# A change to a kernel

A Trainium2 kernel in raw Bass. Each change is traced through the code before it is run; then its result is given, and at the end why.

## The inputs

From the reference program:

~~~python
D_MODEL = 1024
BATCH = 1
SEQ = 128
DEPTH = 1
DEC_BATCH = 1
DEC_SEQ = 512
PAST_LEN = 128
GRID_W = 64
POS_BASE = 10000.0
N_DIR = 2
CONV_W = 4
LN_EPS = 1e-5
RMS_EPS = 1e-6
H_A = 4
DK_A = 128
DV_A = 128
QK_A = H_A * DK_A
W_A = H_A * DV_A
QKV_A = 2 * QK_A + W_A
CHUNK_A = 64
W_B = 512
NB_B = 4
BW_B = W_B // NB_B
LRU_C = 8.0
H_C = 4
DK_C = 128
DV_C = 128
QK_C = H_C * DK_C
W_C = H_C * DV_C
CHUNK_C = 64
N_GROUPS = 4
E_PER_GROUP = 8
N_EXPERTS = N_GROUPS * E_PER_GROUP
TOP_K = 2
D_EXPERT = 256
DN_ALPHA = (2 * DEPTH) ** 0.25
DN_BETA = (8 * DEPTH) ** -0.25
IN_SIZES = (QKV_A, W_B, W_A, N_DIR * H_A, N_DIR * H_A, W_B, QK_C, QK_C, W_C, W_C, N_DIR * H_C, N_DIR * H_C, 3 * D_MODEL)
N_IN = sum(IN_SIZES)
kernel_name = 'hybrid_bidir_deltanet_rglru_mlstm_hmoe_step'
~~~

The reference program's inputs, by name, type and shape:

~~~text
x_prompt: float32 [1, 128, 1024]
x_sample: float32 [1, 512, 1024]
state_delta: float32 [1, 1, 2, 4, 128, 128]
state_lru: float32 [1, 1, 2, 512]
state_mlstm_C: float32 [1, 1, 2, 4, 128, 128]
state_mlstm_n: float32 [1, 1, 2, 4, 128]
state_mlstm_m: float32 [1, 1, 2, 4]
c: float32 [1, 1024]
c_ctx: float32 [1024]
w_mod: float32 [1, 1024, 6144]
b_mod: float32 [1, 6144]
w_in: float32 [1, 1024, 8224]
conv_a: float32 [1, 4, 1536]
delta_a_log: float32 [1, 2, 4]
delta_dt_bias: float32 [1, 2, 4]
delta_norm: float32 [1, 128]
conv_b_w: float32 [1, 4, 512]
conv_b_b: float32 [1, 512]
lru_wa: float32 [1, 2, 4, 128, 128]
lru_ba: float32 [1, 2, 512]
lru_wx: float32 [1, 2, 4, 128, 128]
lru_bx: float32 [1, 2, 512]
lru_lambda: float32 [1, 2, 512]
mlstm_bi: float32 [1, 2, 4]
mlstm_bf: float32 [1, 2, 4]
mlstm_norm: float32 [1, 512]
w_pa: float32 [1, 512, 1024]
w_pb: float32 [1, 512, 1024]
w_pc: float32 [1, 512, 1024]
w_out: float32 [1, 1024, 1024]
ln1_g: float32 [1, 1024]
ln1_b: float32 [1, 1024]
ln2_g: float32 [1, 1024]
ln2_b: float32 [1, 1024]
w_rg: float32 [1, 1024, 4]
b_rg: float32 [1, 4]
w_re: float32 [1, 1024, 32]
b_re: float32 [1, 32]
w_e1: float32 [1, 32, 1024, 256]
w_e3: float32 [1, 32, 1024, 256]
w_e2: float32 [1, 32, 256, 1024]
~~~

## The kernel

This version passes the check below. Parts that the changes do not touch are left out, as marked.

~~~python
import math
import concourse.bass as bass
from concourse import mybir
F32 = mybir.dt.float32
I32 = mybir.dt.int32
ALU = mybir.AluOpType
ACT = mybir.ActivationFunctionType
AX = mybir.AxisListType.X
P = 128
D = 1024
KD = D // P
T_CTX, T_LAT = 128, 512
T = T_CTX + T_LAT
NT = T // P
H = 4
HD = 128
LN_EPS, RMS_EPS = 1e-5, 1e-6
ALPHA = 2.0 ** 0.25
NG, EPG = 4, 8
# ... lines 20 to 25 left out
C_ID, C_TRI, C_ONE, C_NEG, C_SU, C_IOTA, C_COL = 0, 128, 384, 512, 768, 896, 1536
# ... lines 27 to 31 left out
V_BMOD, V_CONVA, V_CONVB, V_CONVBB, V_BA, V_BX, V_LAM, V_DN, V_MN, V_SLRU, V_SN = 0, 48, 96, 112, 116, 124, 132, 140, 141, 145, 153
N_VEC = 161
R_ALOG, R_DT, R_BI, R_BF, R_M, R_BRG, R_BRE = 0, 8, 16, 24, 32, 40, 44
N_ROW = 76
RING = 2
# ... lines 37 to 43 left out
class Steps:
    def __init__(self, nc, name, labels):
        self.sem = nc.alloc_semaphore(name)
        self.at = {x: n + 1 for n, x in enumerate(labels)}
        self.n, self.count = 0, len(labels)
        assert len(self.at) == len(labels), name
    def step(self, *label):
        self.n += 1
        assert self.at[label] == self.n, (label, self.at[label], self.n)
        return self.sem
    def after(self, *label):
        return self.at[label]
# ... lines 56 to 60 left out
    def after(self, *label, turn):
        return (turn + 1) * self.count + self.at[label]
def program(nc, A, O, stop=99):
    cursor = [0]
    def sb(name, shape, dt=F32):
        n = 4
        for s in shape[1:]:
            n *= s
        off = cursor[0]
        cursor[0] = off + (n + 31) // 32 * 32
        assert cursor[0] <= 229344, (name, cursor[0])
        return nc.alloc_sbuf_tensor_at(name, list(shape), dt, offset=off)
    cursor[0] = (nc.sbuf_base + 63) // 64 * 64
    bank = [nc.alloc_psum_tensor(f"bank{i}", [P, 512], F32) for i in range(8)]
    def bc(ap, *shape):
        return ap.to_broadcast(list(shape))
    def heads(ap, n=HD):
        return ap.rearrange("p (h i) -> p h i", h=H)
    cst = sb("cst", [P, N_CONST])
    lev_off = cursor[0]
    cursor[0] += 7168
    cond = nc.alloc_sbuf_tensor_at("cond", [P, KD, 32], F32, offset=lev_off)
    vec = sb("vec", [P, N_VEC])
# ... lines 84 to 94 left out
    ones = cst[:, C_ONE:C_ONE + P]
# ... lines 96 to 106 left out
    def store(sp, out, in_):
        stores[0] += 16
        sp.dma_start(out, in_).then_inc(stored, 16)
# ... lines 110 to 119 left out
    base0 = cursor[0]
# ... lines 121 to 131 left out
    cursor[0] = w_small_off + KD * 32 * 4
# ... lines 133 to 259 left out
    cursor[0] = base0
# ... lines 261 to 339 left out
    with nc.Block("proj1", no_gpsimd_drain=True) as block:
# ... lines 341 to 370 left out
        def _(pe):
# ... lines 372 to 405 left out
            for m in range(5):
                block_ready(pe, m)
                for j in range(4):
# ... lines 409 to 412 left out
                    lat, ctx = bank[2 * (c % 2)], bank[2 * (c % 2) + 1]
# ... lines 414 to 432 left out
                            pe.wait_ge(v1.sem, v1.after("sm", 0))
# ... lines 434 to 442 left out
        def _(act):
# ... lines 444 to 447 left out
            act.wait_ge(v1.sem, v1.after("sm", 5))
            act.activation(spn[:], spn[:], ACT.Exp).then_inc(a1.step("sm", 0), 1)
            act.activation(smg[:, :, 0:8], smg[:, :, 0:8], ACT.Tanh, scale=0.5).then_inc(a1.step("sm", 1), 1)
            act.wait_ge(a1.sem, a1.after("sm", 0))
            act.activation(spn[:], spn[:], ACT.Ln, bias=col(E_ONE)).then_inc(a1.step("sm", 2), 1)
            for c in range(C1):
# ... lines 454 to 465 left out
                        act.wait_ge(v1.sem, v1.after("sm", 11))
# ... lines 467 to 475 left out
                lat = bank[2 * (c % 2)]
# ... lines 477 to 505 left out
        def _(dve):
# ... lines 507 to 513 left out
            dve.tensor_copy(smg[:], bank[6][:, 0:160].rearrange("p (t s) -> p t s", s=32)).then_inc(v1.step("sm", 0), 1)
            dve.wait_ge(v1.sem, v1.after("sm", 0))
# ... lines 516 to 521 left out
            dve.wait_ge(v1.sem, v1.after("sm", 2))
            dve.tensor_scalar(spx[:, 40:80], spx[:, 40:80], -1.0, None, ALU.mult).then_inc(v1.step("sm", 4), 1)
            dve.wait_ge(v1.sem, v1.after("sm", 4))
            dve.scalar_tensor_tensor(spn[:], spx[:], -1.0, spx[:], ALU.mult, ALU.min).then_inc(v1.step("sm", 5), 1)
            dve.wait_ge(a1.sem, a1.after("sm", 2))
            dve.scalar_tensor_tensor(spx[:], spx[:], 0.0, spn[:], ALU.max, ALU.add).then_inc(v1.step("sm", 6), 1)
            dve.wait_ge(v1.sem, v1.after("sm", 6))
# ... lines 529 to 532 left out
            dve.tensor_scalar(hn[:, 0, :], spx[:, 80:88], 2.0, None, ALU.mult).then_inc(v1.step("sm", 9), 1)
            dve.tensor_scalar(hn[:, 1, :], spx[:, 80:88], -4.0, None, ALU.mult).then_inc(v1.step("sm", 10), 1)
            dve.tensor_scalar(smg[:, :, 0:8], smg[:, :, 0:8], 0.5, 0.5, ALU.mult, ALU.add).then_inc(v1.step("sm", 11), 1)
# ... lines 536 to 621 left out
    cursor[0] = stage1_keep
    k_tm = sb("k_tm", [P, NT, H * HD])
    v_tm = sb("v_tm", [P, NT, H * HD])
    stage2_keep = cursor[0]
    gl = nc.alloc_sbuf_tensor_at("dl_gelu", [P, H, T], F32, offset=stage1_keep + NT * H * HD * 4)
# ... lines 627 to 633 stand in the diff
    w_, qk_, qd_, kd_ = (two(x) for x in ("dl_w", "dl_qk", "dl_qd", "dl_kd"))
    tmp = sb("dl_tmp", [P, 2, 240])
    cursor[0] = stage2_keep + 18432
    xb = nc.alloc_sbuf_tensor_at("dl_x", [P, 2, BS, BS], F32, offset=stage2_keep)
    xt = nc.alloc_sbuf_tensor_at("dl_xt", [P, 2, BS, BS], F32, offset=stage2_keep + 8192)
    dt_ = [two(f"dl_dt{b}") for b in range(2)]
    n_off = cursor[0]
    n_all = sb("dl_n", [P, NT, 2, H, P])
# ... lines 642 to 647 stand in the diff
    orms = nc.alloc_sbuf_tensor_at("dl_orms", [P, NT, H * P], F32, offset=n_off + NT * H * P * 4)
    qc_off = stage2_keep + 51584
    assert cursor[0] <= qc_off
# ... lines 651 to 662 stand in the diff
    x_dram = nc.dram_tensor("delta_x_blocks", (2, NT, H, 4, BS, BS), F32, kind="Internal").ap()
    xt_dram = nc.dram_tensor("delta_xt_blocks", (2, NT, H, 4, BS, BS), F32, kind="Internal").ap()
    got_s = nc.alloc_semaphore("got_delta_state")
    got_n = nc.alloc_semaphore("got_n_blocks")
# ... lines 667 to 677 left out
    DENSE = [("q", j) for j in range(4)] + [("k", j) for j in range(4)] + [("v", t) for t in range(NT)] + [("z", j) for j in range(4)]
    pd = Steps(nc, "qkvz_tensor", DENSE)
    ad = Steps(nc, "qkvz_scalar", DENSE)
# ... lines 681 to 702 left out
    lv += [("gl", 0), ("gl", 1), ("gl", 2), ("turn",)] + [(x, i) for i in range(1, BS - 1) for x in ("m", "c")] + [("one",), ("xt",)]
# ... lines 704 to 709 left out
        la += pair("egb", g) + pair("qdec", g) + pair("u", g) + ([("f5", g + 1)] + pair("vb", g + 1) + pair("kd", g + 1)
                                                                 + pair("dT", g + 1) + [("f6", g + 1)] if more else [])
        lv += pair("B", g) + pair("qd", g) + pair("qkm", g) + sil("a", g) + pair("s", g) + ([("x5", g + 1)] if more else []) + sil("b", g) + pair("o", g)
        lv += (pair("w", g + 1) + [("x6", g + 1)] if more else []) + sil("c", g)
# ... lines 714 to 720 stand in the diff
    p3, g3 = Steps(nc, "delta_tensor", lp), Steps(nc, "delta_gpsimd", lg)
    def dense_banks(n):
        if DENSE[n][0] == "z":
            return bank[0], bank[1]
# ... lines 725 to 730 left out
    with nc.Block("delta", no_gpsimd_drain=True) as block:
        @block.sync
        def _(sp):
# ... lines 734 to 751 left out
            def load_inverse(g):
                if g:
                    sp.wait_ge(g3.sem, g3.after("d", g, 1))
                else:
                    sp.wait_ge(g3.sem, g3.after("dt", 1, 1))
                for d in range(2):
                    t = tile_of(g, d)
                    for r in range(4):
                        b = slice(BS * r, BS * r + BS)
                        src = (x_dram if d else xt_dram)[d, t].rearrange("h r i j -> r i h j")[r]
                        sp.dma_start(heads(dt_[g % 2][d][:])[b, :, b], src).then_inc(got_d[g % 2], 16)
                    for r in ((1, 3) if d else (0, 2)):
                        b = slice(BS * r, BS * r + BS)
                        src = (xt_dram if d else x_dram)[d, t].rearrange("h r i j -> r i h j")[r]
                        sp.dma_start(heads(dd_[d][:])[b, :, b], src).then_inc(got_d[g % 2], 16)
# ... lines 767 to 783 left out
        def _(pe):
            def dense_units():
                for n, (kind, j) in enumerate(DENSE):
                    if kind == "z":
                        if j:
                            pe.wait_ge(v3.sem, v3.after("sil", j - 1))
                        else:
                            pe.wait_ge(got_z, 16)
                            pe.wait_ge(ad.sem, ad.after("v", NT - 1))
                        slot = 0
                    else:
# ... lines 795 to 798 left out
                        if n >= 2:
                            pe.wait_ge(ad.sem, ad.after(*DENSE[n - 2]))
                    lat, ctx = dense_banks(n)
                    for k in range(KD):
# ... lines 803 to 809 left out
                        if k == KD - 1:
                            mm.then_inc(pd.step(kind, j), 1)
# ... lines 812 to 818 left out
            def hd(t, h):
                return t[:, P * h:P * h + P]
# ... lines 821 to 840 left out
                        pe.wait_ge(v3.sem, v3.after("A", t - 1, d))
# ... lines 842 to 990 left out
            def gate_unit(j):
# ... lines 992 to 998 left out
                lat, ctx = bank[2 * (j % 2)], bank[2 * (j % 2) + 1]
# ... lines 1000 to 1004 left out
            def square_sum(t):
# ... lines 1006 to 1011 left out
                pe.matmul(r_bank(n % 2)[:, :], ones, osq[:, t, :], start=True, stop=True).then_inc(p3.step("rms", t), 1)
# ... lines 1013 to 1017 left out
            for t in range(NT):
                if t >= 2:
                    pe.wait_ge(v3.sem, v3.after("kt", t - 2))
                else:
                    pe.wait_ge(v3.sem, v3.after("o", NT - 1, 1))
                    pe.wait_ge(ad.sem, ad.after("k", 3))
                for h in range(H):
                    mm = pe.transpose(hd(o_bank(t % 2), h), kc[:, h, tok(t)], ident)
# ... lines 1026 to 1028 left out
        def _(act):
            def evac(*slot):
                for n in finished[slot]:
                    kind, j = DENSE[n]
                    lat, ctx = dense_banks(n)
                    act.wait_ge(pd.sem, pd.after(kind, j))
                    if kind == "z":
# ... lines 1036 to 1042 stand in the diff
                        act.activation(to[:, j, 0:P], ctx[:, 0:P], ACT.Copy, scale=scale).then_inc(ad.step(kind, j), 1)
            def hs(t, h):
                return t[:, P * h:P * h + P]
            def weigh(g):
                for d in range(2):
# ... lines 1048 to 1053 left out
                    for h in range(H):
                        ins = act.activation(hs(w_[d], h), hs(v_tm[:, t, :], h), ACT.Copy, scale=smg[:, t, 4 * d + h:4 * d + h + 1])
                    ins.then_inc(a3.step("vb", g, d), 1)
                for d in range(2):
# ... lines 1058 to 1060 left out
                    for h in range(H):
                        at = 80 + 20 * d + 4 * t + h
# ... lines 1063 to 1082 left out
                    act.wait_ge(v3.sem, v3.after("A", t, d))
# ... lines 1084 to 1096 left out
            for t in range(NT):
                act.wait_ge(p3.sem, p3.after("v", t))
                act.activation(v_tm[:, t, :], bank[4 + t % 4][:, :], ACT.Copy).then_inc(a3.step("v", t), 1)
            evac("sub")
            act.wait_ge(v3.sem, v3.after("norm", QUERIES[-1]))
            for t in range(NT):
                act.wait_ge(p3.sem, p3.after("k", t))
                act.activation(k_tm[:, t, :], bank[4 + t % 4][:, :], ACT.Copy).then_inc(a3.step("k", t), 1)
            weigh(0)
            def fold(x, g):
                act.wait_ge(p3.sem, p3.after(x, g))
                act.activation(f_[:].rearrange("p d h c -> p (d h c)"), bx[:, :], ACT.Copy).then_inc(a3.step(x, g), 1)
            def turned(g):
                for d in range(2):
                    act.wait_ge(p3.sem, p3.after("dT", g, d))
                    act.activation(dd_[d][:], (bx, by)[d][:, :], ACT.Copy).then_inc(a3.step("dT", g, d), 1)
# ... lines 1113 to 1119 left out
            for g in range(NT):
# ... lines 1121 to 1130 left out
                for d in range(2):
# ... lines 1132 to 1134 left out
                    act.activation(u_[d][:], r_bank(d)[:, :], ACT.Copy).then_inc(a3.step("u", g, d), 1)
# ... lines 1136 to 1148 left out
            for n, t in enumerate(DONE):
                act.wait_ge(p3.sem, p3.after("rms", t))
                act.activation(orms[:, t, :], r_bank(n % 2)[:, :], ACT.Ln, scale=1.0 / HD, bias=col(E_RMS)).then_inc(a3.step("oln", t), 1)
# ... lines 1152 to 1154 left out
            for j in range(4):
                act.wait_ge(p3.sem, p3.after("og", j))
                lat, ctx = bank[2 * (j % 2)], bank[2 * (j % 2) + 1]
                act.activation(og[:, j, P:T], lat[:, :], ACT.Tanh, scale=0.5)
                act.activation(og[:, j, 0:P], ctx[:, 0:P], ACT.Tanh, scale=0.5).then_inc(a3.step("og", j), 1)
        @block.gpsimd
        def _(pool):
            pool.memset(dd_[0][:], 0.0).then_inc(g3.step("d", 0, 0), 1)
            for d in range(2):
# ... lines 1164 to 1169 stand in the diff
                if g > 1:
                    for d in range(2):
                        pool.wait_ge(p3.sem, p3.after("u", g - 2, d))
                        pool.memset(dt_[g % 2][d][:], 0.0).then_inc(g3.step("dt", g, d), 1)
                pool.wait_ge(p3.sem, p3.after("x6", g - 1))
                for d in range(2):
                    pool.memset(dd_[d][:], 0.0).then_inc(g3.step("d", g, d), 1)
        @block.vector
        def _(dve):
# ... lines 1179 to 1194 left out
            def gcol(t, d, h):
                at = 20 * d + 4 * t + h
# ... lines 1197 to 1210 left out
            for t in range(NT):
                if t + 1 < NT:
                    arg(t + 1)
                for d in range(2):
                    dve.wait_ge(p3.sem, p3.after("kk", t))
                    dve.wait_ge(a3.sem, a3.after("dec", t, d))
                    for h in range(H):
                        at = 20 * d + 4 * t + h
# ... lines 1219 to 1240 left out
            dve.memset(xb[0:NB, :, :, :].rearrange("p d i j -> p d (i j)")[:, :, 0:BS * BS:BS + 1], 1.0).then_inc(v3.step("one"), 1)
            dve.wait_ge(v3.sem, v3.after("one"))
# ... lines 1243 to 1261 left out
            def weighted(g):
                for d in range(2):
# ... lines 1264 to 1266 left out
                    for h in range(H):
                        at = 40 + 20 * d + 4 * t + h
                        ins = dve.scalar_tensor_tensor(hs(w_[d], h), hs(r_bank(d), h), nbx[:, at:at + 1], hs(w_[d], h), ALU.mult, ALU.add)
                    ins.then_inc(v3.step("w", g, d), 1)
            def silu_z(*slot):
                for n in finished[slot]:
                    kind, j = DENSE[n]
                    if kind == "z":
                        dve.wait_ge(ad.sem, ad.after("z", j))
# ... lines 1276 to 1281 left out
            for g in range(NT):
# ... lines 1283 to 1293 left out
                for d in range(2):
                    dve.wait_ge(a3.sem, a3.after("egb", g, d))
                    dve.tensor_tensor(heads(qd_[d][:]), heads(qd_[d][:]), qkv[:, 0:4, ctok(tile_of(g, d))], ALU.mult).then_inc(v3.step("qd", g, d), 1)
# ... lines 1297 to 1303 left out
                for d in range(2):
                    t = tile_of(g, d)
                    dve.wait_ge(p3.sem, p3.after("kdu", g, d))
                    for h in range(H):
                        at = 40 + 8 * t + 4 * d + h
# ... lines 1309 to 1313 left out
                for d in range(2):
                    t = tile_of(g, d)
                    dve.wait_ge(p3.sem, p3.after("o", g, d))
                    if t in seen:
                        if (g, d) == (0, 1):
                            dve.wait_ge(v3.sem, v3.after("o", 0, 0))
                        dve.tensor_tensor(yC[:, :, tok(t)], yC[:, :, tok(t)], heads(o_bank(d)[:, :]), ALU.add).then_inc(v3.step("o", g, d), 1)
                    else:
                        dve.tensor_copy(yC[:, :, tok(t)], heads(o_bank(d)[:, :])).then_inc(v3.step("o", g, d), 1)
# ... lines 1323 to 1327 left out
            for t in DONE:
                dve.wait_ge(a3.sem, a3.after("ors", t))
                o_, z_ = yC[:, :, tok(t)], yA[:, :, tok(t)]
                dve.scalar_tensor_tensor(o_, o_, vec[:, V_DN:V_DN + 1], heads(orms[:, t, :]), ALU.mult, ALU.mult).then_inc(v3.step("on", t), 1)
# ... lines 1332 to 1339 left out
    if stop <= 4:
        return dict(locals())
    AB, W_BR = 2 * KD, (KD + 4) * P
    ring_off = base0 - RING * 4096 * 4
# ... lines 1344 to 1353 stand in the diff
    sm = two("ml_sm", 48)
    nst, mst = two("ml_n", 4), two("ml_m", 4)
    X_AMAX, X_MLOC, X_M, X_MEND, X_E, X_DEN, X_NDEN = 4, 8, 12, 16, 20, 36, 40
    E_WINT, E_EMT, E_WTOK, E_SINT = 20, 24, 28, 32
    fc = sb("ml_fc", [P, 80])
    aa = sb("ml_a", [P, 2, NT, 4])
    st6 = sb("st6", [P, NT * H, 6])
    mv6 = sb("mv6", [P, NT, H, 2])
    rs6 = sb("rs6", [P, NT, H])
    mrt = sb("mrt", [64, P])
# ... lines 1364 to 1370 stand in the diff
    mrd = nc.dram_tensor("mod_rows", (64, P), F32, kind="Internal").ap()
    got_c = nc.alloc_semaphore("got_mlstm_state")
    got_ab = [nc.alloc_semaphore(f"got_ab{i}") for i in range(3)]
    got_wc = [nc.alloc_semaphore(f"got_c{i}") for i in range(3)]
    got_wo = nc.alloc_semaphore("got_w_out")
# ... lines 1376 to 1385 stand in the diff
    v6 = Steps(nc, "mlstm_norm_vector", [("stat", t, h) for t in NORM_T for h in range(H)] + [("mv", t, h) for t in NORM_T for h in range(H)]
               + [("rec",)] + [("norm", t) for t in NORM_T] + [("y", t) for t in NORM_T])
    p6 = Steps(nc, "mlstm_norm_tensor", [("t", t) for t in NORM_T])
    a6, g6 = Steps(nc, "mlstm_norm_scalar", [("sqrt",)]), Steps(nc, "mlstm_norm_gpsimd", [("og",)])
    p7 = Steps(nc, "merge_ab_tensor", [(x, i) for i in range(AB) for x in ("gate", "proj")])
    a7 = Steps(nc, "merge_ab_scalar", [("sg", i, x) for i in range(AB) for x in ("ctx", "lat")])
    v7 = Steps(nc, "merge_ab_vector", [x for i in range(AB) for x in [("ctx", i), ("lat", i)] + ([("sum", i)] if i % 2 else [])])
    p8c = Steps(nc, "merge_c_tensor", [("gate", 0)] + [x for j in range(KD) for x in ([("gate", j + 1)] if j + 1 < KD else []) + [("proj", j)]])
    a8c = Steps(nc, "merge_c_scalar", [("sg", j) for j in range(KD)])
    v8c = Steps(nc, "merge_c_vector", [(x, j) for j in range(KD) for x in ("pr", "sum")])
    LOOP = 2 * NT
    def pb(d):
        return bank[2 * d]
# ... lines 1399 to 1404 stand in the diff
            def load_ab(i):
                if i >= 3:
                    sp.wait_ge(p7.sem, p7.after("proj", i - 3))
# ... lines 1408 to 1416 left out
                load_ab(i)
            sp.wait_ge(v5.sem, v5.after("mrt"))
            sp.dma_start(mrd, mrt[:]).then_inc(mod_sent, 16)
# ... lines 1420 to 1431 stand in the diff
            for d in range(2):
                sp.wait_ge(p5.sem, p5.after("qc", NT - 1, d))
            load_c(0)
# ... lines 1435 to 1451 left out
        def _(pe):
            def hd(t, h):
                return t[:, P * h:P * h + P]
            def gate(i):
                if i:
                    pe.wait_ge(a7.sem, a7.after("sg", i - 1, "lat"))
# ... lines 1458 to 1465 left out
            def proj(i):
                if i:
                    pe.wait_ge(v7.sem, v7.after("lat", i - 1))
# ... lines 1469 to 1476 left out
            pe.wait_ge(v5.sem, v5.after("half"))
# ... lines 1478 to 1480 left out
            pe.matmul(tiny[:, 40:80], ones, smg[:, :, 24:32], start=True, stop=True).then_inc(p5.step("pre"), 1)
            for g in range(NT):
                for d in range(2):
                    if g:
                        pe.wait_ge(v5.sem, v5.after("t2", g - 1, d))
# ... lines 1486 to 1489 left out
                    mm.then_inc(p5.step("arow", g, d), 1)
                for d in range(2):
                    ts = tok(tile_of(g, d))
                    if g:
                        pe.wait_ge(v5.sem, v5.after("c1", g - 1, d))
                    else:
                        pe.wait_ge(v5.sem, v5.after("mrt"))
                    for h in range(H):
                        mm = pe.matmul(hd(pb(d), h), qc[:, h, ts], kc[:, h, ts], start=True, stop=True)
                    mm.then_inc(p5.step("qk", g, d), 1)
                gate(2 * g)
                for d in range(2):
                    pe.wait_ge(v5.sem, v5.after("pm", g, d))
                    for h in range(H):
                        mm = pe.transpose(hd(qb(d), h), hd(am_[d], h), ident)
                    mm.then_inc(p5.step("pt", g, d), 1)
                proj(2 * g)
                for d in range(2):
                    ts = tok(tile_of(g, d))
                    if g == 0:
                        pe.wait_ge(v5.sem, v5.after("z", 5))
                        pe.wait_ge(v5.sem, v5.after("fc"))
                    elif g == 1:
# ... lines 1513 to 1539 stand in the diff
                pe.wait_ge(v6.sem, v6.after("norm", t))
                if t >= 4:
                    pe.wait_ge(v6.sem, v6.after("y", t - 4))
                else:
                    pe.wait_ge(v5.sem, v5.after("c1", NT - 1, 1))
                    pe.wait_ge(v5.sem, v5.after("t2", NT - 1, 1))
                for h in range(H):
                    mm = pe.transpose(bank[t % 4][:, P * h:P * h + P], h_f[:, t, P * h:P * h + P], ident)
                mm.then_inc(p6.step("t", t), 1)
# ... lines 1549 to 1555 stand in the diff
                if i == AB - 2:
                    norm_turn(NT - 1)
            def gate_c(j):
                s_, x = j % 2, (j + 1) % 3
# ... lines 1560 to 1562 left out
                elif j == 1:
                    pe.wait_ge(a7.sem, a7.after("sg", AB - 1, "lat"))
# ... lines 1565 to 1571 left out
            def proj_c(j):
# ... lines 1573 to 1575 left out
                elif j == 1:
                    pe.wait_ge(v7.sem, v7.after("lat", AB - 1))
# ... lines 1578 to 1587 left out
        def _(act):
            def squash(i):
                act.wait_ge(p7.sem, p7.after("gate", i))
                if i >= 2:
                    act.wait_ge(v7.sem, v7.after("lat", i - 2))
                act.activation(sg[:, i % 2, 0:P], bank[7][:, 0:P], ACT.Tanh, scale=0.5).then_inc(a7.step("sg", i, "ctx"), 1)
                act.activation(sg[:, i % 2, P:T], bank[5][:, :], ACT.Tanh, scale=0.5).then_inc(a7.step("sg", i, "lat"), 1)
            for g in range(NT):
                for d in range(2):
                    act.wait_ge(v5.sem, v5.after("e4", g, d))
                    act.activation(sm[d][:, X_E:X_E + 16], sm[d][:, X_E:X_E + 16], ACT.Exp).then_inc(a5.step("e", g, d), 1)
                for d in range(2):
                    act.wait_ge(v5.sem, v5.after("sub", g, d))
                    act.activation(am_[d][:], am_[d][:], ACT.Exp).then_inc(a5.step("pm", g, d), 1)
                squash(2 * g)
                for d in range(2):
                    act.wait_ge(p5.sem, p5.after("pt", g, d))
                    if g:
                        act.wait_ge(p5.sem, p5.after("pv", g - 1, d))
                    act.activation(pt_[d][:], qb(d)[:, :], ACT.Copy).then_inc(a5.step("pt", g, d), 1)
                for d in range(2):
                    act.wait_ge(a5.sem, a5.after("e", g, d))
                    if g:
                        act.wait_ge(p5.sem, p5.after("cu", g - 1, d))
# ... lines 1612 to 1620 left out
            for j in range(KD):
# ... lines 1622 to 1625 left out
                else:
                    act.wait_ge(v7.sem, v7.after("lat", AB - 2 + j))
# ... lines 1628 to 1630 left out
        def _(dve):
            s4 = lambda d, x: sm[d][:, x:x + 4]
            mTk = lambda k: mT[k // 4][:, k % 4, :]
            def product(i):
                ctx = bank[7] if i < LOOP else tiny
                dst = pr if i % 2 else acc
                dve.wait_ge(p7.sem, p7.after("proj", i))
                dve.wait_ge(a7.sem, a7.after("sg", i, "lat"))
# ... lines 1639 to 1641 left out
                dve.scalar_tensor_tensor(dst[:, P:T], sg[:, i % 2, P:T], 1.0, bank[6][:, :], ALU.add, ALU.mult).then_inc(v7.step("lat", i), 1)
                if i % 2:
                    dve.wait_ge(v7.sem, v7.after("lat", i))
                    dve.tensor_tensor(mTk(i // 2), acc[:], pr[:], ALU.add).then_inc(v7.step("sum", i), 1)
            dve.tensor_scalar(modc[:, 16:24, :], modc[:, 16:24, :], 0.5, None, ALU.mult).then_inc(v5.step("half"), 1)
            dve.wait_ge(p5.sem, p5.after("pre"))
# ... lines 1648 to 1654 stand in the diff
            for d in range(2):
                dve.tensor_tensor(aa[:, d, :, :], smg[:, :, 16 + 4 * d:20 + 4 * d], fc[:, 20 * d:20 * d + 20].rearrange("p (t h) -> p t h", h=H),
                                  ALU.subtract).then_inc(v5.step("a", d), 1)
            def fcol(g, d):
                at = 20 * d + 4 * tile_of(g, d)
                return fc[:, at:at + 4]
            def ftot(g, d):
                at = 40 + 8 * tile_of(g, d) + 4 * d
                return fc[:, at:at + 4]
            for g in range(NT):
                for d in range(2):
                    dve.wait_ge(p5.sem, p5.after("arow", g, d))
                    dve.tensor_reduce(s4(d, X_AMAX), heads(qb(d)[:, :]), AX, ALU.max).then_inc(v5.step("amax", g, d), 1)
                for d in range(2):
                    if g:
                        dve.wait_ge(p5.sem, p5.after("pt", g - 1, d))
                    dve.tensor_tensor(heads(am_[d][:]), heads(qb(d)[:, :]), bc(neg[d].unsqueeze(1), P, H, P),
                                      ALU.add).then_inc(v5.step("am", g, d), 1)
                for d in range(2):
                    dve.wait_ge(v5.sem, v5.after("am", g, d))
                    dve.tensor_reduce(s4(d, X_MLOC), heads(am_[d][:]), AX, ALU.max).then_inc(v5.step("mloc", g, d), 1)
                for d in range(2):
                    dve.wait_ge(v5.sem, v5.after("mloc", g, d))
                    dve.tensor_tensor(s4(d, X_M), s4(d, X_MLOC), mst[d][:], ALU.max).then_inc(v5.step("M", g, d), 1)
                for d in range(2):
                    dve.tensor_tensor(s4(d, X_MEND), s4(d, X_AMAX), mst[d][:], ALU.max).then_inc(v5.step("Mend", g, d), 1)
                for d in range(2):
                    dve.wait_ge(v5.sem, v5.after("Mend", g, d))
                    dve.tensor_tensor(s4(d, E_WINT), mst[d][:], s4(d, X_M), ALU.subtract).then_inc(v5.step("e1", g, d), 1)
# ... lines 1684 to 1686 left out
                for d in range(2):
                    dve.tensor_tensor(s4(d, E_WTOK), aa[:, d, tile_of(g, d), :], s4(d, X_MEND), ALU.subtract).then_inc(v5.step("e3", g, d), 1)
                for d in range(2):
                    dve.tensor_tensor(s4(d, E_SINT), mst[d][:], s4(d, X_MEND), ALU.subtract).then_inc(v5.step("e4", g, d), 1)
                for d in range(2):
                    dve.wait_ge(v5.sem, v5.after("e4", g, d))
                    dve.tensor_tensor(mst[d][:], ftot(g, d), s4(d, X_MEND), ALU.add).then_inc(v5.step("mnew", g, d), 1)
                for d in range(2):
                    dve.tensor_tensor(heads(am_[d][:]), heads(am_[d][:]), bc(s4(d, X_M).unsqueeze(2), P, H, P),
                                      ALU.subtract).then_inc(v5.step("sub", g, d), 1)
                for d in range(2):
                    dve.wait_ge(a5.sem, a5.after("pm", g, d))
                    dve.wait_ge(p5.sem, p5.after("qk", g, d))
                    dve.tensor_tensor(am_[d][:], am_[d][:], pb(d)[:, :], ALU.mult).then_inc(v5.step("pm", g, d), 1)
                for d in range(2):
                    dve.wait_ge(v5.sem, v5.after("pm", g, d))
                    dve.tensor_reduce(s4(d, X_DEN), heads(am_[d][:]), AX, ALU.add).then_inc(v5.step("dsum", g, d), 1)
                product(2 * g)
# ... lines 1705 to 1732 stand in the diff
                for d in range(2):
                    dve.wait_ge(v5.sem, v5.after("den2", g, d))
                    dve.tensor_tensor(s4(d, X_DEN), s4(d, X_DEN), s4(d, E_EMT), ALU.max).then_inc(v5.step("den3", g, d), 1)
                for d in range(2):
                    dve.wait_ge(v5.sem, v5.after("den3", g, d))
                    dve.reciprocal(s4(d, X_DEN), s4(d, X_DEN)).then_inc(v5.step("rden", g, d), 1)
                for d in range(2):
# ... lines 1740 to 1755 stand in the diff
                for h in range(H):
                    dve.bn_stats(st6[:, H * t + h, :], h_f[:, t, P * h:P * h + P]).then_inc(v6.step("stat", t, h), 1)
            for t in NORM_T:
                for h in range(H):
# ... lines 1760 to 1763 left out
            def norm(t):
                dve.wait_ge(v6.sem, v6.after("rec"))
                for h in range(H):
                    x = h_f[:, t, P * h:P * h + P]
                    ins = dve.tensor_scalar(x, x, mv6[:, t, h, 0:1], rs6[:, t, h:h + 1], ALU.subtract, ALU.mult)
                ins.then_inc(v6.step("norm", t), 1)
            def gated(t):
                dve.wait_ge(g6.sem, g6.after("og"))
                dve.wait_ge(p6.sem, p6.after("t", t))
                for h in range(H):
                    ins = dve.scalar_tensor_tensor(yC[:, h, tok(t)], bank[t % 4][:, P * h:P * h + P], vec[:, V_MN + h:V_MN + h + 1],
# ... lines 1775 to 1802 left out
    cursor[0] = stage5_keep
# ... lines 1804 to 1840 left out
    with nc.Block("out", no_gpsimd_drain=True) as block:
# ... lines 1842 to 1916 left out
        def _(dve):
            half = lambda f: slice(512 * f, 512 * f + 512)
# ... lines 1919 to 1949 left out
                dve.wait_ge(v8.sem, v8.after("t1", t))
# ... lines 1951 to 1979 left out
    cursor[0] = route_base
# ... lines 1981 to 2012 left out
    cursor[0] = low_off + 8192
# ... lines 2014 to 2044 left out
    with nc.Block("route", no_gpsimd_drain=True) as block:
# ... lines 2046 to 2088 left out
        def _(dve):
# ... lines 2090 to 2098 left out
            lg, le = lgt[:, :, 0:NG], lgt[:, :, NG:].rearrange("p t (g e) -> p t g e", g=NG)
# ... lines 2100 to 2180 left out
            dve.tensor_tensor(more[:, 2, :], more[:, 1, :], more[:, 0, :], ALU.subtract).then_inc(v9.step("before"), 1)
# ... lines 2182 to 2331 left out
    def pe_units(pe):
# ... lines 2333 to 2369 left out
        def ffn2(n, halves=2):
# ... lines 2371 to 2376 left out
            for f in range(2):
                for k in range(2):
                    for hs, w in parts(n):
                        at = D * k + 512 * f
# ... lines 2381 to 2553 left out
    cursor[0] = rows_off + 2 * D * 4
# ... lines 2555 to 2623 left out
def host_layout(i):
# ... lines 2625 to 2636 left out
    at = {0: 1536, 1: 2576, 2: 0, 3: 512, 4: 1024, 5: 3088, 6: 3600, 7: 4112, 8: 2048, 9: 4624}
# ... lines 2638 to 2689 left out
OUTPUTS = {"lru": (P, 8), "delta": (2, P, H * HD), "mc": (2, P, H * HD), "mn": (2, P, H), "mm": (8,), "y": (T, D)}
def build(nc, shapes, stop=99):
    A = {n: nc.dram_tensor(f"in_{n}", s, mybir.dt.from_np(d), kind="ExternalInput").ap() for n, (s, d) in shapes.items()}
    O = {n: nc.dram_tensor(f"out_{n}", s, F32, kind="ExternalOutput").ap() for n, s in OUTPUTS.items()}
# ... lines 2694 to 2708 left out
~~~

## The check

Each version is built for the chip and then run in the instruction-level simulator with its race detector on. The run must end, and the outputs must be finite and agree with the reference within bounds. A version can fail by a data race, a semaphore race, a deadlock, NaN or inf, wrong values, a read of memory that it has not written, or a refusal by the build. The simulator fills memory that was never written with NaN and refuses most reads of bytes that still belong to an earlier tile.

## Change 1, to the kernel above

~~~diff
--- before.py
+++ after.py
@@ -627,7 +627,7 @@
     HC = CW // 2
     KEYS, QUERIES = [4, 5, 6, 7], [0, 1, 2, 3]
     BS, NB = 32, 4 * H * NT
-    ring_hole = base0 - 4096 * 4 + NT * H * HD * 4
+    ring_hole = base0 - 4096 * 4 + NT * H * (HD + 4) * 4
     cursor[0] = stage2_keep
     def two(name, w=H * HD):
         return [sb(f"{name}{d}", [P, w]) for d in range(2)]
@@ -642,6 +642,7 @@
     rs_last = nc.alloc_sbuf_tensor_at("dl_rs", [P, CW], F32, offset=cursor[0])
     rs = [xc[:, i, :] for i in range(3)] + [rs_last[:]] + [xc[:, i, :] for i in range(4)]
     f_ = sb("dl_f", [P, 2, H, 64])
+    u1_off = cursor[0]
     cursor[0] += 2048
     nbx = sb("dl_nb", [P, 80])
     osq = nc.alloc_sbuf_tensor_at("dl_osq", [P, NT, H * P], F32, offset=n_off)
@@ -651,12 +652,13 @@
     cursor[0] = qc_off
     qc = sb("qc", [P, H, T])
     kc = nc.alloc_sbuf_tensor_at("kc", [P, H, T], F32, offset=base0 + 8 * CW * 4)
-    vc_tm = nc.alloc_sbuf_tensor_at("vc_tm", [P, NT, H * HD], F32, offset=base0 - 4096 * 4)
+    HN = HD + 4
+    vc_tm = nc.alloc_sbuf_tensor_at("vc_tm", [P, NT, H, HN], F32, offset=base0 - 4096 * 4)
     s_ = [nc.alloc_sbuf_tensor_at(f"dl_s{d}", [P, H * HD], F32, offset=lev_off + 2048 * d) for d in range(2)]
-    dd_ = [nc.alloc_sbuf_tensor_at(f"dl_d{d}", [P, H * HD], F32, offset=(lev_off + 4096, ring_hole + 4096)[d]) for d in range(2)]
+    dd_ = [nc.alloc_sbuf_tensor_at(f"dl_d{d}", [P, H * HD], F32, offset=(lev_off + 4096, ring_hole + 2048)[d]) for d in range(2)]
     gx = nc.alloc_sbuf_tensor_at("dl_gx", [P, 120], F32, offset=lev_off + 6144)
     eg = nc.alloc_sbuf_tensor_at("dl_eg", [P, 120], F32, offset=lev_off + 6656)
-    u_ = [nc.alloc_sbuf_tensor_at(f"dl_u{d}", [P, H * HD], F32, offset=ring_hole + 2048 * d) for d in range(2)]
+    u_ = [nc.alloc_sbuf_tensor_at(f"dl_u{d}", [P, H * HD], F32, offset=(ring_hole, u1_off)[d]) for d in range(2)]
     og = nc.alloc_sbuf_tensor_at("og", [P, H, T], F32, offset=base0)
     kc_tm = nc.alloc_sbuf_tensor_at("kc_tm", [P, NT, H * HD], F32, offset=stage1_keep)
     n_dram = nc.dram_tensor("delta_n_blocks", (NT, 2, H, 4, BS, BS), F32, kind="Internal").ap()
@@ -714,7 +716,7 @@
     lp += [("og", 0)] + [("rms", t) for t in DONE] + [("og", 1), ("og", 2)] + [("kt", t) for t in range(NT)] + [("og", 3)]
     la += [("osq", t) for t in DONE] + [("oln", t) for t in DONE] + [("ors", t) for t in DONE] + [("og", j) for j in range(4)]
     lv += [x for t in DONE for x in (("on", t), ("oz", t))] + [("kt", t) for t in range(NT)]
-    lg = [("d", 0, 0)] + [("dt", 0, d) for d in range(2)] + [("d", 0, 1)] + [("dt", 1, d) for d in range(2)]
+    lg = [("d", 0, 0)] + [("dt", 0, d) for d in range(2)] + [("d", 0, 1), ("one",)] + [("dt", 1, d) for d in range(2)]
     for g in range(1, NT):
         lg += (pair("dt", g) if g > 1 else []) + pair("d", g)
     v3, a3 = Steps(nc, "delta_vector", lv), Steps(nc, "delta_scalar", la)
@@ -1036,7 +1038,7 @@
                         act.activation(yA[:, j, P:T], lat[:, :], ACT.Tanh, scale=0.5)
                         act.activation(yA[:, j, 0:P], ctx[:, 0:P], ACT.Tanh, scale=0.5).then_inc(ad.step(kind, j), 1)
                     elif kind == "v":
-                        act.activation(vc_tm[:, j, :], lat[:, :], ACT.Copy).then_inc(ad.step(kind, j), 1)
+                        act.activation(vc_tm[:, j, :, 0:HD], heads(lat[:, :]), ACT.Copy).then_inc(ad.step(kind, j), 1)
                     else:
                         to, scale = (qc, 1.0) if kind == "q" else (kc, HD ** -0.5)
                         act.activation(to[:, j, P:T], lat[:, :], ACT.Copy, scale=scale)
@@ -1164,6 +1166,7 @@
                 pool.memset(dt_[0][d][:], 0.0).then_inc(g3.step("dt", 0, d), 1)
             pool.wait_ge(pd.sem, pd.after("k", 3))
             pool.memset(dd_[1][:], 0.0).then_inc(g3.step("d", 0, 1), 1)
+            pool.memset(vc_tm[:, :, :, HD:HN], 1.0).then_inc(g3.step("one"), 1)
             for d in range(2):
                 pool.memset(dt_[1][d][:], 0.0).then_inc(g3.step("dt", 1, d), 1)
             for g in range(1, NT):
@@ -1344,10 +1347,11 @@
     mT = [nc.alloc_sbuf_tensor_at(f"mT{i}", [P, 4, T], F32, offset=o) for i, o in enumerate((ring_off, stage1_keep + NT * H * HD * 4))]
     rows_off = ring_off + 20480
     w_ab = [nc.alloc_sbuf_tensor_at(f"w_ab{i}", [P, KD + 4, P], F32, offset=o) for i, o in enumerate(
-        (ring_off + 10240, ring_off + 16384 + 10240, base0 + 10240))]
+        (ring_off + 10240, stage2_keep + 45248, base0 + 10240))]
     cursor[0] = stage2_keep
     h_f = sb("h_f", [P, NT, H * HD])
-    am_, pt_, kw_, t1_, c_ = (two(x) for x in ("ml_am", "ml_pt", "ml_kw", "ml_t1", "ml_c"))
+    am_, pt_, kw_ = (two(x) for x in ("ml_am", "ml_pt", "ml_kw"))
+    t1_, c_ = ([sb(f"{x}{d}", [P, H, HN]) for d in range(2)] for x in ("ml_t1", "ml_c"))
     w_out = nc.alloc_sbuf_tensor_at("w_out", [P, KD, D], F32, offset=stage2_keep)
     cursor[0] = max(cursor[0], stage2_keep + KD * D * 4)
     stage5_keep = cursor[0]
@@ -1364,7 +1368,7 @@
     sg = sb("sg", [P, 2, T])
     pr = sb("pr", [P, T])
     acc = sb("acc", [P, T])
-    assert cursor[0] <= qc_off
+    assert cursor[0] <= stage2_keep + 45248 and stage2_keep + 45248 + 6144 <= qc_off
     w_c = [nc.alloc_sbuf_tensor_at(f"w_c{i}", [P, KD + 4, P], F32, offset=o) for i, o in enumerate(
         (ring_off + 10240, qc_off, base0 + 8 * CW * 4))]
     rows = nc.alloc_sbuf_tensor_at("rows", [P, 4, 2, D], F32, offset=rows_off)
@@ -1376,10 +1380,12 @@
     got_rows = nc.alloc_semaphore("got_mod_rows")
     mod_sent = nc.alloc_semaphore("mod_rows_sent")
     lv5 = both("amax", "am", "mloc", "M", "Mend", "e1", "e2", "e3", "e4", "mnew", "sub", "pm", "dsum",
-               "t1", "den", "c0", "n0", "t2", "n1", "c1", "nden", "den2", "den3", "rden", "h")
+               "t1", "c0", "t2", "c1", "nden", "den2", "den3", "rden", "h")
     lv5 = [y for x in lv5 for y in ([x, ("hsum",) + x[1:]] if x[0] == "h" and (x[1] > 2 or x[1:] == (0, 1)) else [x])]
-    tile1 = [i for i, x in enumerate(lv5) if x[1] == 1][0]
-    v5 = Steps(nc, "mlstm_vector", [("half",), ("mrt",), ("z", 0), ("z", 1), ("z", 2), ("z", 3), ("z", 4), ("z", 5), ("fc",), ("a", 0), ("a", 1)]
+    at = lv5.index(("c1", 0, 1)) + 1
+    lv5[at:at] = [("nout", 0), ("nout", 1)]
+    tile1 = [i for i, x in enumerate(lv5) if len(x) == 3 and x[1] == 1][0]
+    v5 = Steps(nc, "mlstm_vector", [("half",), ("mrt",), ("z", 0), ("z", 2), ("z", 3), ("z", 5), ("fc",), ("a", 0), ("a", 1)]
                + lv5[:tile1] + [("init", 0), ("init", 1), ("init", 2), ("init", 3)] + lv5[tile1:])
     a5, p5 = Steps(nc, "mlstm_scalar", both("e", "pm", "pt", "kw")), Steps(nc, "mlstm_tensor", [("pre",)] + both("arow", "qk", "pt", "qc", "pv", "cu"))
     NORM_T = range(NT)
@@ -1399,6 +1405,12 @@
     def qb(d):
         return bank[2 * d + 1]
     tiny = bank[4]
+    def wide(d):
+        return pb(d)[:, 0:3 * HN].rearrange("p (h i) -> p h i", i=HN)
+    def fourth(d):
+        return tiny[:, HN * d:HN * d + HN]
+    def with_sum(d, h):
+        return (wide(d)[:, h, :] if h < 3 else fourth(d))[:, 0:HD + 1]
     with nc.Block("mlstm", no_gpsimd_drain=True) as block:
         @block.sync
         def _(sp):
@@ -1420,12 +1432,13 @@
             load_ab(3)
             for d in range(2):
                 sp.wait_ge(v5.sem, v5.after("c1", 0, d))
-                store(sp, O["mc"][d], c_[d][:])
+                store(sp, heads(O["mc"][d]), c_[d][:, :, 0:HD])
+                sp.wait_ge(v5.sem, v5.after("nout", d))
                 store(sp, O["mn"][d], nst[d][:])
                 store(sp, O["mm"][4 * d:4 * d + 4].rearrange("(a b) -> a b", a=1), mst[d][0:1, :])
             sp.wait_ge(stored, stores[0])
             for d in range(2):
-                sp.dma_start(c_[d][:], A["s_mc"][d]).then_inc(got_c, 16)
+                sp.dma_start(c_[d][:, :, 0:HD], heads(A["s_mc"][d])).then_inc(got_c, 16)
             sp.wait_ge(got_c, 32)
             for i in range(4, AB):
                 load_ab(i)
@@ -1513,27 +1526,23 @@
                         pe.wait_ge(got_c, 32)
                         pe.wait_ge(v5.sem, v5.after("init", 3))
                     if g:
-                        pe.wait_ge(v5.sem, v5.after("n1", g - 1, 1))
+                        pe.wait_ge(v5.sem, v5.after("c1", g - 1, 1))
                     for h in range(H):
-                        pe.matmul(hd(pb(d), h), qc[:, h, ts], hd(c_[d], h), start=True, stop=True)
-                    for h in range(H):
-                        mm = pe.matmul(tiny[:, 16 + 4 * d + h:17 + 4 * d + h], qc[:, h, ts], nst[d][:, h:h + 1], start=True, stop=True)
+                        mm = pe.matmul(with_sum(d, h), qc[:, h, ts], c_[d][:, h, 0:HD + 1], start=True, stop=True)
                     mm.then_inc(p5.step("qc", g, d), 1)
                 for d in range(2):
                     t = tile_of(g, d)
                     pe.wait_ge(a5.sem, a5.after("pt", g, d))
                     for h in range(H):
-                        mm = pe.matmul(hd(qb(d), h), hd(pt_[d], h), vc_tm[:, t, P * h:P * h + P], start=True, stop=True)
+                        mm = pe.matmul(hd(qb(d), h), hd(pt_[d], h), vc_tm[:, t, h, 0:HD], start=True, stop=True)
                     mm.then_inc(p5.step("pv", g, d), 1)
                 gate(2 * g + 1)
                 for d in range(2):
                     t = tile_of(g, d)
                     pe.wait_ge(a5.sem, a5.after("kw", g, d))
-                    pe.wait_ge(v5.sem, v5.after("den", g, 1))
+                    pe.wait_ge(v5.sem, v5.after("t1", g, 1))
                     for h in range(H):
-                        pe.matmul(hd(pb(d), h), hd(kw_[d], h), vc_tm[:, t, P * h:P * h + P], start=True, stop=True)
-                    for h in range(H):
-                        mm = pe.matmul(tiny[:, 24 + 4 * d + h:25 + 4 * d + h], hd(kw_[d], h), ones[:, 0:1], start=True, stop=True)
+                        mm = pe.matmul(with_sum(d, h), hd(kw_[d], h), vc_tm[:, t, h, 0:HD + 1], start=True, stop=True)
                     mm.then_inc(p5.step("cu", g, d), 1)
                 proj(2 * g + 1)
             def norm_turn(t):
@@ -1549,7 +1558,7 @@
             for i in range(LOOP, AB):
                 gate(i)
                 if i == LOOP:
-                    pe.wait_ge(v5.sem, v5.after("n1", NT - 1, 1))
+                    pe.wait_ge(v5.sem, v5.after("c1", NT - 1, 1))
                 proj(i)
                 if LOOP < i < AB - 1:
                     norm_turn(i - LOOP - 1)
@@ -1648,7 +1657,6 @@
             dve.tensor_copy(mrt[:], bank[0][0:64, 0:P]).then_inc(v5.step("mrt"), 1)
             for d in range(2):
                 dve.memset(c_[d][:], 0.0).then_inc(v5.step("z", 3 * d), 1)
-                dve.memset(nst[d][:], 0.0).then_inc(v5.step("z", 3 * d + 1), 1)
                 dve.memset(mst[d][:], 0.0).then_inc(v5.step("z", 3 * d + 2), 1)
             dve.tensor_copy(fc[:], tiny[:, 0:80]).then_inc(v5.step("fc"), 1)
             dve.wait_ge(v5.sem, v5.after("fc"))
@@ -1705,28 +1713,27 @@
                 for d in range(2):
                     dve.wait_ge(p5.sem, p5.after("qc", g, d))
                     dve.wait_ge(a5.sem, a5.after("e", g, d))
-                    dve.tensor_tensor(heads(t1_[d][:]), heads(pb(d)[:, :]), bc(s4(d, E_WINT).unsqueeze(2), P, H, HD),
+                    dve.tensor_tensor(t1_[d][:, 0:3, 0:HD + 1], wide(d)[:, :, 0:HD + 1], bc(sm[d][:, E_WINT:E_WINT + 3].unsqueeze(2), P, 3, HD + 1), ALU.mult)
+                    dve.tensor_scalar(t1_[d][:, 3, 0:HD + 1], fourth(d)[:, 0:HD + 1], sm[d][:, E_WINT + 3:E_WINT + 4], None,
                                       ALU.mult).then_inc(v5.step("t1", g, d), 1)
-                dve.wait_ge(p5.sem, p5.after("qc", g, 1))
-                for d in range(2):
-                    dve.tensor_tensor(s4(d, X_NDEN), tiny[:, 16 + 4 * d:20 + 4 * d], s4(d, E_WINT), ALU.mult).then_inc(v5.step("den", g, d), 1)
-                for d in range(2):
-                    dve.tensor_tensor(heads(c_[d][:]), heads(c_[d][:]), bc(s4(d, E_SINT).unsqueeze(2), P, H, HD),
+                for d in range(2):
+                    dve.tensor_tensor(c_[d][:, :, 0:HD + 1], c_[d][:, :, 0:HD + 1], bc(s4(d, E_SINT).unsqueeze(2), P, H, HD + 1),
                                       ALU.mult).then_inc(v5.step("c0", g, d), 1)
-                for d in range(2):
-                    dve.tensor_tensor(nst[d][:], nst[d][:], s4(d, E_SINT), ALU.mult).then_inc(v5.step("n0", g, d), 1)
                 for d in range(2):
                     dve.wait_ge(p5.sem, p5.after("pv", g, d))
                     dve.wait_ge(v5.sem, v5.after("t1", g, d))
-                    dve.tensor_tensor(t1_[d][:], t1_[d][:], qb(d)[:, :], ALU.add).then_inc(v5.step("t2", g, d), 1)
-                for d in range(2):
-                    dve.wait_ge(p5.sem, p5.after("cu", g, 1))
-                    dve.wait_ge(v5.sem, v5.after("n0", g, d))
-                    dve.tensor_tensor(nst[d][:], nst[d][:], tiny[:, 24 + 4 * d:28 + 4 * d], ALU.add).then_inc(v5.step("n1", g, d), 1)
-                for d in range(2):
-                    dve.tensor_tensor(c_[d][:], c_[d][:], pb(d)[:, :], ALU.add).then_inc(v5.step("c1", g, d), 1)
-                for d in range(2):
-                    dve.tensor_tensor(s4(d, X_DEN), s4(d, X_DEN), s4(d, X_NDEN), ALU.add).then_inc(v5.step("nden", g, d), 1)
+                    dve.tensor_tensor(t1_[d][:, :, 0:HD], t1_[d][:, :, 0:HD], heads(qb(d)[:, :]), ALU.add).then_inc(v5.step("t2", g, d), 1)
+                for d in range(2):
+                    dve.wait_ge(p5.sem, p5.after("cu", g, d))
+                    dve.wait_ge(v5.sem, v5.after("c0", g, d))
+                    dve.tensor_tensor(c_[d][:, 0:3, 0:HD + 1], c_[d][:, 0:3, 0:HD + 1], wide(d)[:, :, 0:HD + 1], ALU.add)
+                    dve.tensor_tensor(c_[d][:, 3, 0:HD + 1], c_[d][:, 3, 0:HD + 1], fourth(d)[:, 0:HD + 1], ALU.add).then_inc(v5.step("c1", g, d), 1)
+                if g == 0:
+                    for d in range(2):
+                        dve.wait_ge(v5.sem, v5.after("c1", 0, d))
+                        dve.tensor_copy(nst[d][:], c_[d][:, :, HD]).then_inc(v5.step("nout", d), 1)
+                for d in range(2):
+                    dve.tensor_tensor(s4(d, X_DEN), s4(d, X_DEN), t1_[d][:, :, HD], ALU.add).then_inc(v5.step("nden", g, d), 1)
                 for d in range(2):
                     dve.wait_ge(v5.sem, v5.after("nden", g, d))
                     dve.scalar_tensor_tensor(s4(d, X_DEN), s4(d, X_DEN), -1.0, s4(d, X_DEN), ALU.mult, ALU.max).then_inc(v5.step("den2", g, d), 1)
@@ -1740,16 +1747,16 @@
                     t = tile_of(g, d)
                     again = g > 2 or (g, d) == (0, 1)
                     dve.wait_ge(v5.sem, v5.after("rden", g, d))
-                    out = t1_[d][:] if again else h_f[:, t, :]
-                    dve.tensor_tensor(heads(out), heads(t1_[d][:]), bc(s4(d, X_DEN).unsqueeze(2), P, H, HD), ALU.mult).then_inc(v5.step("h", g, d), 1)
+                    value = t1_[d][:, :, 0:HD]
+                    dve.tensor_tensor(value if again else heads(h_f[:, t, :]), value, bc(s4(d, X_DEN).unsqueeze(2), P, H, HD), ALU.mult).then_inc(v5.step("h", g, d), 1)
                     if again:
                         dve.wait_ge(v5.sem, v5.after("h", g, d))
-                        dve.tensor_tensor(h_f[:, t, :], h_f[:, t, :], t1_[d][:], ALU.add).then_inc(v5.step("hsum", g, d), 1)
+                        dve.tensor_tensor(heads(h_f[:, t, :]), heads(h_f[:, t, :]), value, ALU.add).then_inc(v5.step("hsum", g, d), 1)
                 product(2 * g + 1)
                 if g == 0:
                     dve.wait_ge(got_c, 32)
                     for d in range(2):
-                        dve.tensor_copy(nst[d][:], vec[:, V_SN + 4 * d:V_SN + 4 * d + 4]).then_inc(v5.step("init", 2 * d), 1)
+                        dve.tensor_copy(c_[d][:, :, HD], vec[:, V_SN + 4 * d:V_SN + 4 * d + 4]).then_inc(v5.step("init", 2 * d), 1)
                         dve.tensor_copy(mst[d][:], row[:, R_M + 4 * d:R_M + 4 * d + 4]).then_inc(v5.step("init", 2 * d + 1), 1)
             dve.wait_ge(v5.sem, v5.after("hsum", NT - 1, 1))
             for t in NORM_T:
~~~

### Trace

1. Hunks in order.
- `ring_hole` moves from base0-6144 to base0-5824.
- `u1_off` names the 2048-byte hole after `f_`.
- `vc_tm` becomes [P,5,4,132]. `dd_[1]` goes to `ring_hole`+2048 and `u_[1]` to `u1_off`.
- `lg` gains ("one",). The "v" evacuation writes columns 0:128. Pool memsets columns 128:132 to 1.0.
- `w_ab[1]` goes to `stage2_keep`+45248. `t1_` and `c_` become [P,4,132]. The space assert is changed.
- `lv5` loses den, n0, n1 and gains nout. The "z" labels shrink and `tile1` filters on length 3.
- `wide`, `fourth` and `with_sum` are new, over banks 0, 2 and 4.
- The stores and reload of `c_` are sliced, and nout is awaited.
- PE: qc and cu make 129 columns per head, head 3 going to `tiny` (bank 4). Waits on n1 and den become c1 and t1.
- DVE: t1, c0, t2, c1, nout, nden, h and init are rewritten.

2. Ring space. `vc_tm` takes 5*4*132*4 = 10560 bytes from base0-16384, so it ends at base0-5824. `u_[0]` ends at base0-3776 and `dd_[1]` at base0-1728. Both stay below base0. `mT[0]` fills `ring_off`..+10240 and `w_ab[0]` ends at +16384, where `vc_tm` starts. The old `w_ab[1]` at +26624 would have met `vc_tm`'s new end at +26944, which is why it moved.

3. Does `u_[1]` hit live bytes? In the delta block the hole is shared only with `rs_last`, placed at the start of `f_`. Scalar writes `u_` after `act.wait_ge(v3.sem, v3.after("norm", QUERIES[-1]))`, the same condition `f_` already depends on. No printed access of `rs_last` follows it. `nbx` starts after the hole.

4. Stage 5 space in bytes from `stage2_keep`:
- `h_f` 10240; six buffers of 2048 give 22528; four of 2112 give 30976; the max with `w_out` gives 32768.
- `sm` 33152, `nst`/`mst` 33280, `fc` 33600, `aa` 33760, `st6` 34240, `mv6` 34400, `rs6` 34496, `mrt` 35008.
- `sg` 40128, `pr` 42688, `acc` 45248.

The first assert term holds with equality. `w_ab[1]` ends at 51392, under 51584.

5. Who writes the ones column before it is read? Code order on Pool is d00, dt00, dt01, d01, one, dt10, dt11, matching `lg`. Column 128 is written after `pool.wait_ge(pd.sem, pd.after("k", 3))`, so the k weights are done. `load_inverse(0)` waits for `g3.after("dt", 1, 1)` = 7, which requires the fifth increment. Sync therefore has the memset's completion before the block ends, and the first reader is `cu` in the next block. The activation writes other columns. Closed by that wait.

6. Step counters of `v5`. The head is half, mrt, z0, z2, z3, z5, fc, a0, a1, and the code steps `3*d` and `3*d+2`: 0, 2, 3, 5. Tile 0 then steps t1, c0, t2, c1, nout 0, nout 1, nden; `lv5` inserts nout after ("c1",0,1). ("nout", 1) has length 2, so `tile1` skips it and lands on ("amax",1,0). The init steps follow tile 0's last hsum, as in the code. No printed wait names a removed label.

7. State path. `c_` is memset over all 132 columns, so the sum column starts at 0. At g=0, `nst` copies column 128 after c1, and Sync waits nout before storing it. Sync waits for all stores before reloading columns 0:128. DVE waits `got_c` 32 before writing column 128. PE at g=1 waits got_c and ("init", 3). `nst` needs no memset, because its copy precedes its only printed read. Closed.

8. Operands. `wide(d)` spans 396 columns of one bank; head 2 ends at column 393. `fourth(0)` is columns 0:132 of bank 4 and `fourth(1)` is 132:264. Each matmul output has 129 columns inside one bank and is a single start/stop group, so a later bit clear cancels no sum. Each DVE instruction has one PSUM tensor input; the pointer scalar in the fourth-head multiply is SBUF. GpSimd touches no PSUM. In `c1` and `t1` the unsignalled first operation writes columns apart from the second.

9. `tiny` against its other users. `fc` reads columns 0:80, and PE at g=0 waits ("fc") before qc. After the loop, proj(LOOP) waits ("c1", 4, 1), which follows all reads of `fourth`. `cu` waits ("t1", g, 1), after both t1 reads of bank 4. Both directions across phases close.

10. Within a phase, is bank 4 kept to one engine? The old code read `tiny` only after `dve.wait_ge(p5.sem, p5.after("qc", g, 1))`, when both directions had been written. That line is removed. DVE now waits ("qc", g, 0) and ("e", g, 0), then reads `wide(0)` and `fourth(0)[:, 0:HD + 1]`, bank 4 columns 0:129.

11. PE at the same moment, g=0: after `qc` for d=0 increments, the loop goes on to d=1. The z, fc and (for g≥1) c1 waits are already met. The fourth matmul, `with_sum(1, 3)`, writes bank 4 columns 132:261. Nothing makes it wait for DVE's t1 of d=0, and nothing makes that t1 wait for ("qc", g, 1). Disjoint columns do not help: the Trainium skill's PSUM page says two engines on one bank and quadrant collide even at disjoint columns, and both accesses cover all 128 partitions.

12. The same question for `cu`. The old n1 waited `p5.after("cu", g, 1)`. Now c1 for d=0 waits only ("cu", g, 0), then reads `fourth(0)`, while PE may write `fourth(1)` for cu d=1. PE's remaining wait there is Scalar's ("kw", g, 1), not a DVE read. This repeats at g=0, a middle g=2 and g=4.

13. Could some other wait give the order? For g=0, DVE's t1 d=0 follows product(0), which waits proj(0). PE issues proj(0) before qc, so it orders nothing about qc d=1. Scalar's "e" comes early. In c1, `pv` and c0 precede cu. No printed line closes either pair.

14. Are the other banks safe? `wide(0)` is bank 0 and `wide(1)` bank 2, each used for one direction; qk of the next tile waits ("c1", g-1, d). `qb` is guarded by t2. Only bank 4 is shared by both directions.

15. Weighing: layout, labels, ones column and arithmetic hold. The fault is bank 4: PE's write for direction 1 and DVE's read for direction 0 are unordered, first at tile 0's qc/t1 and again at cu/c1. Values could come out right in the simulator, since the columns differ, but the race detector should report a PSUM bank conflict. The forecast is a data race; a pass remains possible only if disjoint columns of one bank are not counted.

Verdict before the run: it fails with a data race (chance of passing: 14 in 100).

### Result

The version failed with a data race.

~~~text
PsumBankConflict: PSUM bank conflict (core 0): DVE READ(bank4) and the earlier PE WRITE(bank4) both use PSUM bank 4, partitions 0-31, and nothing orders them: the earlier instruction is PE instruction #1537 and engine DVE is only synchronized with PE instructions through #1533.
Prior Instruction I-4072 :  PE Matmult out=[dt.float32@bank4_set+132:[[512, 128], [1, 129]]] in=[dt.float32@ml_c1_3899_set+396:[[528, 128], [1, 129]], dt.float32@qc_1572_set+1920:[[2560, 128], [1, 128]]] start_tensor_calc=True stop_tensor_calc=True tile_size=(128, 128) tile_position=(0, 0)  update:S[mlstm_tensor]++1
Current Instruction I-5308 : DVE TensorScalarPtr out=[dt.float32@ml_t10_3896_set+396:[[528, 128], [1, 129]]] in=[dt.float32@bank4_set:[[512, 128], [1, 129]], dt.float32@ml_sm0_3901_set+23:[[48, 128], [1, 1]]] op0=AluOpType.mult reverse0=False op1=AluOpType.bypass reverse1=False apply_transpose=False is_tensor_scalar_addr=False is_scalar_tensor_tensor=False is_tensor_tensor_scan=False negate_second_output=False  update:S[mlstm_vector]++1
~~~

## Trying a fix

Steps 10 to 12 found this: PE #1537 is qc for direction 1, head 3 (`bank4`+132), and DVE, synchronized through #1533, reads `fourth(0)` in t1. The t1 wait must cover ("qc", g, 1); the same slip in c1 needs ("cu", g, 1).

~~~diff
--- before.py
+++ after.py
@@ -1712,5 +1712,5 @@
                 product(2 * g)
                 for d in range(2):
-                    dve.wait_ge(p5.sem, p5.after("qc", g, d))
+                    dve.wait_ge(p5.sem, p5.after("qc", g, 1))
                     dve.wait_ge(a5.sem, a5.after("e", g, d))
                     dve.tensor_tensor(t1_[d][:, 0:3, 0:HD + 1], wide(d)[:, :, 0:HD + 1], bc(sm[d][:, E_WINT:E_WINT + 3].unsqueeze(2), P, 3, HD + 1), ALU.mult)
@@ -1725,5 +1725,5 @@
                     dve.tensor_tensor(t1_[d][:, :, 0:HD], t1_[d][:, :, 0:HD], heads(qb(d)[:, :]), ALU.add).then_inc(v5.step("t2", g, d), 1)
                 for d in range(2):
-                    dve.wait_ge(p5.sem, p5.after("cu", g, d))
+                    dve.wait_ge(p5.sem, p5.after("cu", g, 1))
                     dve.wait_ge(v5.sem, v5.after("c0", g, d))
                     dve.tensor_tensor(c_[d][:, 0:3, 0:HD + 1], c_[d][:, 0:3, 0:HD + 1], wide(d)[:, :, 0:HD + 1], ALU.add)
~~~

Both directions' bank 4 writes now finish before DVE reads the bank. The reverse order already stands: cu waits t1 of direction 1, and the next qc waits c1 of direction 1. No cycle arises, since qc needs no t1 of its own tile and cu needs only t1 and kw. No count or space changes. The remaining risk is a later fault that the first conflict hid, in the new layout or the left-out lines. Chance of passing: 88 in 100.

The patched version passed the check.

The run confirms that both bank 4 pairs are ordered for the race detector; the patched version was not run on a chip. The patch cures the fault and keeps the packed layout. Since the waits stand before the `wide(d)` operations too, direction 0's bank 0 multiply can no longer overlap direction 1's `qc`; waiting just before the `fourth(d)` operations would keep that. The c1 wait was not tested alone. "cu needs only t1 and kw" holds for cu's own waits; in PE order `pv` and `gate(2 * g + 1)` also come first.

## Why change 1 failed

The Trainium skill's PSUM page gives the rule: two different engines at once on one bank and quadrant collide, even at disjoint columns. The error is raised, and colliding readers mostly get wrong data.

Before the change, `dve.wait_ge(p5.sem, p5.after("qc", g, 1))` stood ahead of each tile's first reads of `tiny`, and `dve.wait_ge(p5.sem, p5.after("cu", g, 1))` ahead of that tile's later ones. The change keeps only waits for ("qc", g, d) and ("cu", g, d), so direction 0's read of bank 4 and direction 1's matmul into it are unordered. A chip is exposed to harm whenever the two accesses overlap (not run).

The trace in hindsight. The forecast of a data race was right. Steps 10 and 11 decided it, and both hold. The sums of steps 2 and 4 recount correctly, up to 45248 and 51392. Step 12's second pair, cu against c1, appears in no message, and no run shows it alone; the patched version closes it with `p5.after("cu", g, 1)`. Step 13 is wrong that c0 precedes cu: cu waits for t1, and nothing orders c0 before it. Its conclusion stands, since c0 waits for no cu either. The patched version keeps the layout, ones column and labels of steps 2 to 8, so those doubts are settled as far as the check reaches. Step 3 rests partly on left-out lines: the value of `CW` and the uses of `rs_last`.

To carry over. When per-direction results are packed into one shared PSUM bank and a wait for both directions is dropped, check that each access by another engine is still ordered, before or after, against every matmul into that bank and quadrant, not only those into its own columns.
